# A change to a kernel

A Trainium2 kernel in raw Bass. Each change is traced through the code before it is run; then its result is given, and at the end why.

## The inputs

From the reference program:

~~~python
D_MODEL = 1024
BATCH = 1
SEQ = 512
DEPTH = 2
HEAD_DIM = 64
A_HEADS = 8
A_KV_HEADS = 2
B_HEADS = 8
B_KV_HEADS = 2
IDX_HEADS = 8
IDX_DIM = 64
WINDOW = 128
BLOCK = 128
TOPK_MAX = 256
ROPE_THETA = 10000.0
D_FF = ((-(-8 * D_MODEL // 3)) + 255) // 256 * 256
ALPHA = (2.0 * DEPTH) ** 0.25
BETA = (8.0 * DEPTH) ** -0.25
A_Q = A_HEADS * HEAD_DIM
A_KV = A_KV_HEADS * HEAD_DIM
B_Q = B_HEADS * HEAD_DIM
B_KV = B_KV_HEADS * HEAD_DIM
I_Q = IDX_HEADS * IDX_DIM
I_K = IDX_DIM
I_W = IDX_HEADS
_PIECES = [A_Q, A_KV, A_KV, B_Q, B_KV, B_KV, I_Q, I_K]
SPLITS = [int(v) for v in np.cumsum(_PIECES)]
D_IN = SPLITS[-1] + I_W
kernel_name = "hybrid_swa_sink_dsa_deepnorm_adaln"
_drawn_inputs = setup_inputs
def setup_inputs(seed: int = 0) -> dict:
    key = jax.random.key(seed)
    ks = jax.random.split(key, 20)
    f32 = jnp.float32
    nrm = lambda k, shape, s: jax.random.normal(k, shape, f32) * s
    x = nrm(ks[0], (BATCH, SEQ, D_MODEL), 1.0)
    c = nrm(ks[1], (BATCH, D_MODEL), 1.0)
    offset = jax.random.randint(ks[2], (BATCH, 1), 0, 1024, dtype=jnp.int32)
    positions = offset + jnp.arange(SEQ, dtype=jnp.int32)[None, :]
    w_ada = nrm(ks[3], (DEPTH, D_MODEL, 6 * D_MODEL), 0.5 * D_MODEL ** -0.5)
    b_ada = nrm(ks[4], (DEPTH, 6 * D_MODEL), 0.01)
    col_scale = np.ones((D_IN,), np.float32)
    col_scale[SPLITS[1]:SPLITS[2]] = BETA
    col_scale[SPLITS[4]:SPLITS[5]] = BETA
    w_in = nrm(ks[5], (DEPTH, D_MODEL, D_IN), D_MODEL ** -0.5) * jnp.asarray(col_scale)
    attn_sinks = nrm(ks[6], (DEPTH, A_HEADS), 1.0)
    g_a = 1.0 + nrm(ks[7], (DEPTH, A_Q), 0.02)
    g_b = 1.0 + nrm(ks[8], (DEPTH, B_Q), 0.02)
    w_o = nrm(ks[9], (DEPTH, A_Q + B_Q, D_MODEL), BETA * (A_Q + B_Q) ** -0.5)
    ln1_g = 1.0 + nrm(ks[10], (DEPTH, D_MODEL), 0.02)
    ln1_b = nrm(ks[11], (DEPTH, D_MODEL), 0.02)
    w_gate = nrm(ks[12], (DEPTH, D_MODEL, D_FF), D_MODEL ** -0.5)
    w_up = nrm(ks[13], (DEPTH, D_MODEL, D_FF), D_MODEL ** -0.5)
    w_down = nrm(ks[14], (DEPTH, D_FF, D_MODEL), BETA * D_FF ** -0.5)
    ln2_g = 1.0 + nrm(ks[15], (DEPTH, D_MODEL), 0.02)
    ln2_b = nrm(ks[16], (DEPTH, D_MODEL), 0.02)
    return {"x": x, "c": c, "positions": positions, "w_ada": w_ada, "b_ada": b_ada,
            "w_in": w_in, "attn_sinks": attn_sinks, "g_a": g_a, "g_b": g_b, "w_o": w_o,
            "ln1_g": ln1_g, "ln1_b": ln1_b, "w_gate": w_gate, "w_up": w_up, "w_down": w_down,
            "ln2_g": ln2_g, "ln2_b": ln2_b}
def setup_inputs(seed=0):
    import zlib
    import numpy as np
    out = dict(_drawn_inputs(seed))
    spreads = {}
    factors = {'attn_sinks': 4.013, 'g_a': 6.032, 'g_b': 5.72}
    for name, (base, spread) in spreads.items():
        noise = np.random.default_rng([zlib.crc32(name.encode()), seed]).standard_normal(out[name].shape)
        drawn = base * np.exp(spread * noise) if base else spread * noise
        out[name] = __import__('jax').numpy.asarray(drawn.astype(out[name].dtype))
    for name, factor in factors.items():
        out[name] = (out[name] * factor).astype(out[name].dtype)
    return out
~~~

## The kernel

This version passes the check below. Parts that the changes do not touch are left out, as marked.

~~~python
from contextlib import ExitStack
import numpy as np
import concourse.bass as bass
from concourse import mybir
F32 = mybir.dt.float32
F32R = mybir.dt.float32r
I32 = mybir.dt.int32
ALU = mybir.AluOpType
ACT = mybir.ActivationFunctionType
P = 128
D_MODEL, SEQ, DEPTH = 1024, 512, 2
HD = 64
HEADS = 8
KV_HEADS = 2
PAIRS = HEADS // KV_HEADS
# ... lines 16 to 20 left out
T = SEQ // P
KD = D_MODEL // P
HALF = D_MODEL // 2
FC = D_FF // P
FG = (12, FC - 12)
PW = 1024
CW = (512, 328, 512, 256, 512)
CK = (2, 2, 2, 4, 2)
CP = tuple(KD // k for k in CK)
C0P = tuple(sum(CP[:c]) for c in range(5))
WO_P = sum(CP)
GU_P = (WO_P + 8, WO_P + 8 + 2 * FG[0] + FG[0])
DN_P = (GU_P[0] + 2 * FG[0], GU_P[1] + 2 * FG[1])
NP = DN_P[1] + FG[1]
RING = 4
assert NP % RING == 0 and NP == 92 and D_MODEL == 1024 and SEQ == 512
PHASES = [(C0P[c], CP[c]) for c in range(5)] + [(WO_P, 4), (WO_P + 4, 4)]
for _g in range(2):
    PHASES += [(DN_P[_g], FG[_g] // 2), (DN_P[_g] + FG[_g] // 2, FG[_g] // 2)]
WO0, WO1, DN00, DN01, DN10, DN11 = range(5, 11)
BANKS = {0: 0, 1: 4, 2: 0, 3: 0, WO0: 0, WO1: 4, DN00: 0, DN01: 4, DN10: 4, DN11: 0}
GU_BANK = (4, 0)
UNITS = [("A", t) for t in range(T)] + [("B", 0), ("B", 1), ("B", 3), ("B", 2)]
IDX_TILES = (3, 2, 1)
# ... lines 45 to 50 left out
PT_RING = 4
# ... lines 52 to 62 left out
AFFINE_AT = (0, 8, 18, 28)
EARLY_ROUNDS = 1
ROUND_TILES = {5 * n // 2: (IDX_TILES if n < 4 else (3, 1)) for n in range(TOPK // 8 - EARLY_ROUNDS)}
# ... lines 66 to 71 stand in the diff
def keys_of(unit):
    kind, t = unit
    lo = max(t - 1, 0) * P if kind == "A" else 0
    return lo, (t + 1) * P
def build_trunk(nc, x, c_col, positions, inv_freq, weights, w_ada, b_ada, ln_col, ln_row, sinks, g_col, out):
    with ExitStack() as ctx:
        def sb(name, shape, dt=F32, on=ctx):
            return on.enter_context(nc.sbuf_tensor(name, shape, dt))
        def sem(name):
            return ctx.enter_context(nc.semaphore(name))
        bank = [ctx.enter_context(nc.psum_tensor(f"bank{i}", [P, 512], F32)) for i in range(8)]
        w_raw = sb("w_raw", [P, RING, PW])
        w_hi = sb("w_hi", [P, RING, PW], F32R)
        w_lo = sb("w_lo", [P, RING, PW], F32R)
        xs = sb("xs", [P, T, D_MODEL])
        hT_hi = sb("hT_hi", [P, KD, SEQ], F32R)
        hT_lo = sb("hT_lo", [P, KD, SEQ], F32R)
        scratch = sb("scratch", [P, PW])
        ada_w = sb("ada_w", [P, RING, PW])
        ada_acc = sb("ada_acc", [P, 2, PW])
        gt_row = sb("gt_row", [P, D_MODEL])
        g_row = sb("g_row", [P, D_MODEL])
        b_row = sb("b_row", [P, D_MODEL])
        ident = sb("ident", [P, P])
        ones = sb("ones", [P, P])
        band = sb("band", [P, 2 * P])
        cos_t = sb("cos_t", [P, T, HD])
        sin_t = sb("sin_t", [P, T, HD])
        cc = sb("cc", [P, 2, KD])
        modb = sb("modb", [P, 6 * DEPTH, KD])
# ... lines 102 to 105 left out
        nsink = sb("nsink", [P, DEPTH, HEADS])
# ... lines 107 to 118 left out
        with ExitStack() as att:
            pq = sb("pq", [P, 2, T, 512], on=att)
            pk = sb("pk", [P, T, 256], on=att)
# ... lines 122 to 124 left out
            qT = sb("qT", [P, 2, PAIRS, SEQ], on=att)
            kiT = sb("kiT", [P, SEQ], on=att)
            kT = sb("kT", [P, 2, KV_HEADS, SEQ], on=att)
            scores = sb("scores", [P, SC_W], on=att)
            pT = sb("pT", [P, PT_RING, 512], on=att)
# ... lines 130 to 135 stand in the diff
            silu_g = sb("silu_g", [P, 2, SEQ], on=ffn)
# ... lines 137 to 143 stand in the diff
        row_in = sem("row_in")
        c_in = sem("c_in")
        out_ready = sem("out_ready")
        out_done = sem("out_done")
        consts = sem("consts")
# ... lines 149 to 151 left out
        piece_used = sem("piece_used")
        tile_done = sem("tile_done")
# ... lines 154 to 157 left out
        h_hi = sem("h_hi")
        h_lo = sem("h_lo")
# ... lines 160 to 189 left out
        z_done = sem("z_done")
        xhat_ready = sem("xhat_ready")
        affine_done = sem("affine_done")
        gate_read = sem("gate_read")
        gu_ready = sem("gu_ready")
# ... lines 195 to 200 stand in the diff
        gt_spread = sem("gt_spread")
        gt_taken = sem("gt_taken")
        dve_step = sem("dve_step")
        rope_angle = sem("rope_angle")
        rope_table = sem("rope_table")
# ... lines 206 to 209 left out
        def gained(p):
            l, j = p // NP, (p % NP - WO_P) % 4
            return [(slice(kk * 512, (kk + 1) * 512), gcol[:, l, j // 2, (2 * j + kk) % 4:(2 * j + kk) % 4 + 1])
                    for kk in range(2)]
        def slot(l, p):
            return (l * NP + p) % RING
        def place(q, t):
            return WO0_ORDER.index(t) if q == WO0 else t
        def wait_phase(eng, l, q, t):
            if place(q, t) < T - 1:
                eng.wait_ge(tile_done, l * 33 + 3 * q + place(q, t) + 1)
            else:
                eng.wait_ge(piece_used, used(l, PHASES[q][0] + PHASES[q][1] - 1))
        def dve_chunks(stage, t):
# ... lines 224 to 229 stand in the diff
            return 20 * l + 4 * c + t + 1
        def at_roped(l, c, t):
            return (12 * l if c % 2 == 0 else 8 * l) + 4 * (c // 2) + t + 1
# ... lines 233 to 236 left out
        def at_z(l, q, t):
            return 24 * l + 4 * (q - WO0) + t + 1
# ... lines 239 to 251 left out
        def wait_pT(eng, l, u, h):
            flat = [(a, b) for a in range(8) for b in range(HEADS) if (a, b) <= (u, h)]
            n_dve = sum(on_dve(a, b) for a, b in flat)
            if on_dve(u, h):
                eng.wait_ge(pT_dve, l * dve_heads + n_dve)
            else:
                eng.wait_ge(pT_act, l * (64 - dve_heads) + len(flat) - n_dve)
        def back(u, h, n):
# ... lines 260 to 267 left out
        def rotate(engine, c, t):
# ... lines 269 to 272 left out
            engine.tensor_tensor(b[:, :, 0:n], v[:, :, n:HD], over_heads(sin_t, 0, n), ALU.mult)
            engine.tensor_tensor(b[:, :, n:HD], v[:, :, 0:n], over_heads(sin_t, n, HD), ALU.mult)
            return engine.tensor_tensor(a, v, over_heads(cos_t, 0, HD), ALU.mult)
        def rotate_sum(engine, c, t):
            _, (v, a, b) = rope_views(c, t)
            return engine.tensor_tensor(v, a, b, ALU.add)
        block = ctx.enter_context(nc.Block())
# ... lines 280 to 292 stand in the diff
                    sp.dma_start(w_raw[:, s, :], weights[i * RING + s]).then_inc(raw_in[s], 16)
            for t in range(T):
                for half in range(2):
                    sp.wait_ge(out_ready, 2 * t + half + 1)
                    cols = slice(half * HALF, (half + 1) * HALF)
                    sp.dma_start(out[t][:, cols], xs[:, t, cols]).then_inc(out_done, 16)
            sp.wait_ge(out_done, 16 * 2 * T)
        @block.gpsimd
        def _(pool):
            fetched = [2 * KD]
# ... lines 303 to 310 stand in the diff
                n = rs_index(l, r)
                pool.wait_ge(rs_asked, n + 1)
                nc.gpsimd.tensor_tensor(rs_out[:, n:n + 1], rs_in[:, n:n + 1], minus_half[:], ALU.pow)\
                    .then_inc(rs_done, 1)
            def rope(l, c, t):
                pool.wait_ge(proj_evac, at_chunk(l, c, t))
                if at_roped(l, c, t) > 1:
                    pool.wait_ge(roped, at_roped(l, c, t) - 1)
                rotate(nc.gpsimd, c, t).then_inc(rotated, 1)
                pool.wait_ge(rotated, at_roped(l, c, t))
                rotate_sum(nc.gpsimd, c, t).then_inc(roped, 1)
            def gain(l, j):
                p = l * NP + WO_P + j
                pool.wait_ge(raw_in[p % RING], 16 * (p // RING + 1))
                for cols, g in gained(p):
                    m = nc.gpsimd.tensor_scalar(w_raw[:, p % RING, cols], w_raw[:, p % RING, cols], g, None, ALU.mult)
                m.then_inc(weight_gained, 1)
            def gained_low_half(l, j):
# ... lines 329 to 331 left out
                nc.gpsimd.tensor_tensor(w_lo[:, p % RING, :], w_raw[:, p % RING, :],
                                        w_hi[:, p % RING, :].bitcast(F32), ALU.subtract).then_inc(lo_ready, 1)
            def affine(stage, t):
                pool.wait_ge(row_in, 32 * stage)
                pool.wait_ge(x_transposed, at_tile(stage, t))
# ... lines 337 to 345 left out
            def ln_rows(stage):
                if stage > 1:
                    pool.wait_ge(affine_done, at_tile(stage - 2, T - 1))
                pool.dma_start(g_row[:], ln_row[stage - 1, 0:1, :].to_broadcast([P, D_MODEL])).then_inc(row_in, 16)
                pool.dma_start(b_row[:], ln_row[stage - 1, 1:2, :].to_broadcast([P, D_MODEL])).then_inc(row_in, 16)
            nc.gpsimd.memset(minus_half[:], -0.5).then_inc(pool_step, 1)
            nc.gpsimd.memset(ident[:], 0.0).then_inc(pool_step, 1)
            nc.gpsimd.memset(band[:], 0.0).then_inc(pool_step, 1)
            nc.gpsimd.memset(ones[:], 1.0).then_inc(consts, 1)
            pool.wait_ge(pool_step, 3)
            nc.gpsimd.affine_select(out=ident[:], in_=ident[:], compare_op=ALU.not_equal, fill=1.0, base=0,
                                    pattern=[[-1, P]], channel_multiplier=1).then_inc(consts, 1)
            nc.gpsimd.affine_select(out=band[:, 0:P], in_=band[:, 0:P], compare_op=ALU.is_ge, fill=NEG, base=-1,
# ... lines 359 to 364 stand in the diff
                    pool.wait_ge(tables_ready, 1)
                for t in range(T):
                    rope(l, 0, t)
# ... lines 368 to 370 left out
                for g in range(KV_HEADS):
                    other = slice((1 - g) * HD, (2 - g) * HD)
                    nc.gpsimd.memset(kT[other, :, g, :], 0.0).then_inc(keys_zeroed, 1)
                    pool.wait_ge(keys_zeroed, 2 * l + g + 1)
                if l == 0:
                    ada_fetch(ASIDE_FROM + RING)
                    pool.wait_ge(small_in, 16 * 6)
# ... lines 378 to 395 left out
                if l == 0:
                    base = 5 * KD + RING
                    with pool.Fori(0, FG[0] // 2) as i:
                        for j in range(KD):
                            pool.wait_ge(ada_used, i * KD + (base + j - RING + 1))
                            pool.dma_start(ada_w[:, j % RING, :], w_ada[i + (base + j) // KD, (base + j) % KD])\
                                .then_inc(ada_in[j % RING], 16)
# ... lines 403 to 408 left out
        def _(pe):
            nc.tensor.sem_inc(piece_used, RING)
            def wait_piece(l, p):
                pe.wait_ge(hi_ready, converted(l, p))
                pe.wait_ge(lo_ready, converted(l, p))
            def split_product(dst, a_hi, a_lo, b_hi, b_lo, first, last):
                pe.matmul(dst, a_hi, b_hi, start=first, stop=False)
                pe.matmul(dst, a_hi, b_lo, start=False, stop=False)
                return pe.matmul(dst, a_lo, b_hi, start=False, stop=last)
            def transpose_x(stage, t, b0):
                if stage == 0:
                    pe.wait_ge(x_in[t], 16)
                    pe.wait_ge(consts, 4)
                else:
                    pe.wait_ge(xhat_ready, at_tile(stage - 1, t))
                if t >= 2:
                    pe.wait_ge(h_scaled_dve, scaled_dve(stage, t - 2))
                    pe.wait_ge(h_scaled_act, at_tile(stage, t - 2))
                for k in range(KD):
                    m = pe.transpose(bank[b0 + 2 * (t % 2) + k // 4][:, (k % 4) * P:(k % 4 + 1) * P],
# ... lines 429 to 441 stand in the diff
                    m = pe.matmul(bank[b + half][:], ones[:], scratch[:, half * 512:(half + 1) * 512],
                                  start=True, stop=True)
                m.then_inc(gt_spread, 1)
            def accumulate(l, q, j0, j1, a_hi, a_lo, nk, width, wait_tile):
                p0, n = PHASES[q]
                for j in range(j0, j1):
                    wait_piece(l, p0 + j)
                    s = slot(l, p0 + j)
                    for t in range(T):
                        if j == 0:
                            wait_tile(t)
                        rows = slice(t * P, (t + 1) * P)
# ... lines 454 to 459 left out
                        if t == T - 1:
                            m.then_inc(piece_used, 1)
                        elif j == n - 1:
                            m.then_inc(tile_done, 1)
            def finish_tile(l, q, t, a_hi, a_lo, wait_tile):
                p0, n = PHASES[q]
                rows = slice(t * P, (t + 1) * P)
                if n == 4:
                    wait_tile(t)
                for j in range(n - 4, n):
                    if t == 0:
                        wait_piece(l, p0 + j)
                    s = slot(l, p0 + j)
                    for kk in range(2):
                        k = 2 * j + kk
                        cols = slice(kk * 512, (kk + 1) * 512)
                        m = split_product(bank[BANKS[q] + t][:], a_hi[:, k, rows], a_lo[:, k, rows],
                                          w_hi[:, s, cols], w_lo[:, s, cols], k == 0, k == 2 * n - 1)
                    if t == T - 1:
                        m.then_inc(piece_used, 1)
                if t < T - 1:
# ... lines 481 to 506 stand in the diff
                def wait_tile(t):
                    if c == 1:
                        pe.wait_ge(h_scaled_dve, scaled_dve(2 * l, T - 1))
                        pe.wait_ge(h_scaled_act, at_tile(2 * l, T - 1))
                    else:
                        pe.wait_ge(proj_evac, at_chunk(l, (None, None, 0, 2, 3)[c], t))
                accumulate(l, c, j0, j1, hT_hi, hT_lo, CK[c], CW[c], wait_tile)
            def finish_queries(l, t):
                p0, n = PHASES[2]
                rows = slice(t * P, (t + 1) * P)
                for j in range(2, n):
                    if t == 0:
                        wait_piece(l, p0 + j)
# ... lines 520 to 525 left out
                    if t == T - 1:
                        m.then_inc(piece_used, 1)
                if t < T - 1:
                    m.then_inc(tile_done, 1)
            def project_keys(l, j, tiles):
                p = PHASES[3][0] + j
                s = slot(l, p)
                for t in tiles:
# ... lines 534 to 537 left out
                    rows = slice(t * P, (t + 1) * P)
# ... lines 539 to 646 left out
            def project_qb(l, t, j):
# ... lines 648 to 652 left out
                rows = slice(t * P, (t + 1) * P)
# ... lines 654 to 663 left out
            def out_first(l, t):
                p0, n = PHASES[WO0]
# ... lines 666 to 670 left out
                rows = slice(t * P, (t + 1) * P)
# ... lines 672 to 745 left out
            def down(l, g, half):
                q = DN00 + 2 * g + half
                last = (g, half) == (1, 1)
                def wait_tile(t):
                    if half == 0 and t == 0:
                        pe.wait_ge(gu_lo_ready, gu_before(l, g) + FG[g])
                    if q == DN00 and t == 0:
                        pe.wait_ge(h_scaled_dve, scaled_dve(2 * l + 1, T - 1))
                        pe.wait_ge(h_scaled_act, at_tile(2 * l + 1, T - 1))
                        pe.wait_ge(z_done, at_z(l, WO0, T - 1))
# ... lines 756 to 760 left out
                    elif q == DN10:
                        pe.wait_ge(z_done, at_z(l, DN01, t))
# ... lines 763 to 769 left out
                if not last:
                    accumulate(l, q, 2 if q == DN00 else 0, PHASES[q][1], gu_hi, gu_lo, 2, 512, wait_tile)
                    return
                accumulate(l, q, 0, PHASES[q][1] - 4, gu_hi, gu_lo, 2, 512, wait_tile)
                for t in range(T):
# ... lines 775 to 782 stand in the diff
                project_first(l)
                project(l, 1, 0, 4)
                project(l, 2, 0, 1)
# ... lines 786 to 825 left out
                for t in range(T):
                    finish_tile(l, WO1, t, hT_hi, hT_lo, wait_wo1)
                    if t == 0:
                        pe.wait_ge(z_done, at_z(l, WO0, T - 1))
# ... lines 830 to 838 left out
        def _(act):
            conv = [0]
            def convert(l, upto):
                while conv[0] < min(l * NP + upto, DEPTH * NP):
                    p = conv[0]
                    if WO_P <= p % NP < WO_P + 8:
                        act.wait_ge(weight_gained, 8 * l + p % NP - WO_P + 1)
                    else:
                        act.wait_ge(raw_in[p % RING], 16 * (p // RING + 1))
                    act.wait_ge(piece_used, p + 1)
                    nc.scalar.activation(w_hi[:, p % RING, :], w_raw[:, p % RING, :], ACT.Copy).then_inc(hi_ready, 1)
                    conv[0] += 1
# ... lines 851 to 866 stand in the diff
                m.then_inc(h_scaled_act, 1)
                convert(stage // 2, upto)
# ... lines 869 to 875 stand in the diff
                if c in (0, 2, 4):
                    if l > 0 and c == 0:
                        act.wait_ge(qk_transposed, at_chunk(l - 1, 4, t))
                    elif l > 0 and c == 2:
                        act.wait_ge(p_transposed, 64 * l)
                    nc.scalar.activation(pq[:, (c // 2) % 2, t, :], src[:], ACT.Copy).then_inc(proj_evac, 1)
                elif c == 1:
                    if l > 0:
                        act.wait_ge(qk_transposed, at_chunk(l - 1, 3, t))
                    for d in range(2):
                        nc.scalar.activation(pk[:, t, d * HD:(d + 1) * HD], src[:, 0:HD], ACT.Copy)
# ... lines 887 to 889 left out
                    nc.scalar.activation(wi[:, t, :], src[:, HD + 2 * P:HD + 2 * P + HEADS], ACT.Copy,
                                         scale=HEADS ** -0.5 * HD ** -0.5).then_inc(proj_evac, 1)
                else:
# ... lines 893 to 895 left out
                    nc.scalar.activation(v_a[:, t, P:P + HD], src[:, P:P + HD], ACT.Copy).then_inc(proj_evac, 1)
# ... lines 897 to 903 left out
            def copy_keys(l, c):
# ... lines 905 to 907 left out
                for g in range(KV_HEADS):
                    half = slice(g * HD, (g + 1) * HD)
                    nc.scalar.activation(kT[half, c // 2, g, :], bank[5 if c == 1 else 0][half, :], ACT.Copy)\
                        .then_inc(qk_ready, 1 if (c, g) == (1, 0) else 2)
            def relu(l, i, h):
                act.wait_ge(idx_scored, 24 * l + 8 * i + h + 1)
                part = index_bank(h)[:, 0:(IDX_TILES[i] + 1) * P]
# ... lines 915 to 968 left out
            def feed(l, g):
                p0 = GU_P[g]
                f0 = gu_before(l, g)
                s0 = slot(l, p0)
                with act.Fori(0, FG[g] // 2) as i:
                    for f in range(2):
                        act.wait_ge(piece_used, i * 4 + used(l, p0 + 2 * f))
                        nc.scalar.activation(silu_g[:, f, :], bank[GU_BANK[g] + 2 * f][:], ACT.Silu)\
                            .then_inc(gate_read, 1)
                        for j in (2 * f + 4, 2 * f + 5):
                            s = (s0 + j) % RING
                            act.wait_ge(raw_in[s], i * 16 + 16 * ((l * NP + p0 + j) // RING + 1))
                            act.wait_ge(piece_used, i * 4 + (l * NP + p0 + j + 1))
                            nc.scalar.activation(w_hi[:, s, :], w_raw[:, s, :], ACT.Copy).then_inc(hi_ready, 1)
                        act.wait_ge(gu_ready, i * 2 + (f0 + f + 1 + 2))
                        nc.scalar.activation(gu_hi[:, bass.ds(i * 2 + f, 1), :], gu[:, f:f + 1, :], ACT.Copy)\
# ... lines 985 to 1007 stand in the diff
                convert(l, C0P[3] + 1)
                copy_keys(l, 1)
                for n in range(6):
                    for h in range(4):
                        relu(l, n // 2, 4 * (n % 2) + h)
                    if n == 0:
                        convert(l, C0P[3] + 2)
                    elif n <= T:
                        evacuate(l, 2, n - 1)
                convert(l, C0P[4] + 3)
# ... lines 1018 to 1042 left out
        def _(dve):
# ... lines 1044 to 1046 left out
            def step(ins):
                steps[0] += 1
                ins.then_inc(dve_step, 1)
                dve.wait_ge(dve_step, steps[0])
            def convert(l, upto):
                while conv[0] < min(l * NP + upto, DEPTH * NP):
                    p = conv[0]
                    dve.wait_ge(hi_ready, p + 1)
                    if WO_P + 4 <= p % NP < WO_P + 8:
                        dve.wait_ge(weight_gained, 8 * l + p % NP - WO_P + 1)
                        dve.wait_ge(lo_ready, p)
                    nc.vector.tensor_tensor(w_lo[:, p % RING, :], w_raw[:, p % RING, :],
                                            w_hi[:, p % RING, :].bitcast(F32), ALU.subtract).then_inc(lo_ready, 1)
                    conv[0] += 1
            def ada_group(g, k0=0, k1=KD):
                for k in range(k0, k1):
                    n = g * KD + k
# ... lines 1064 to 1074 stand in the diff
                    nc.vector.tensor_scalar(ada_acc[:, g % 2, :], ada_w[:, n % RING, :], cc[:, 1, 0:1], None,
                                            ALU.mult).then_inc(ada_used, 1)
                else:
                    nc.vector.scalar_tensor_tensor(out=ada_acc[:, g % 2, :], in0=ada_w[:, n % RING, :],
                                                   scalar=cc[:, 1, k:k + 1], in1=ada_acc[:, g % 2, :],
                                                   op0=ALU.mult, op1=ALU.add).then_inc(ada_used, 1)
            def take_mod(g, b, c0=0):
                dve.wait_ge(mod_reduced, g + 1)
                nc.vector.tensor_tensor(mod[:, g, :], bank[b][:, c0:c0 + KD], modb[:, g, :], ALU.add)\
                    .then_inc(mod_taken, 1)
                dve.wait_ge(mod_taken, g + 1)
# ... lines 1086 to 1095 left out
            def gate_diagonal(l, which):
# ... lines 1097 to 1099 left out
                else:
                    dve.wait_ge(h_lo, at_tile(2 * l + 1, T - 1))
                step(nc.vector.tensor_scalar(mod[:, g, :], mod[:, g, :], 1.0, None, ALU.add))
                nc.vector.tensor_tensor(scratch[:].rearrange("p (k s) -> p k s", k=KD),
                                        ident[:].unsqueeze(1).to_broadcast([P, KD, P]),
                                        mod[:, g, :].unsqueeze(2).to_broadcast([P, KD, P]), ALU.mult)\
                    .then_inc(gt_diag, 1)
            def take_gate(l, which, b):
                dve.wait_ge(gt_spread, 2 * l + which + 1)
                for half in range(2):
                    m = nc.vector.tensor_copy(gt_row[:, half * 512:(half + 1) * 512], bank[b + half][:])
                m.then_inc(gt_taken, 1)
# ... lines 1112 to 1122 stand in the diff
                m.then_inc(h_scaled_dve, 1)
# ... lines 1124 to 1130 stand in the diff
                if at_roped(l, c, t) > 1:
                    dve.wait_ge(roped_dve, at_roped(l, c, t) - 1)
                step(rotate(nc.vector, c, t))
                rotate_sum(nc.vector, c, t).then_inc(roped_dve, 1)
            def add_index_head(l, i, h):
# ... lines 1136 to 1139 left out
                part = index_bank(h)[:, 0:w]
                sc = scores[:, SC_AT[t]:SC_AT[t] + w]
                weight = wi[:, t, h:h + 1]
                if h == 0:
                    nc.vector.tensor_scalar(sc, part, weight, None, ALU.mult).then_inc(idx_acc, 1)
# ... lines 1145 to 1205 left out
            def norm_y(l, u):
# ... lines 1207 to 1209 left out
                total = rowsum[:, b, :]
                if kind == "A":
                    dve.wait_ge(sink_exp, 4 * l + u + 1)
                    step(nc.vector.tensor_tensor(es[:, b, :], rowsum[:, b, :], es[:, b, :], ALU.add))
                    total = es[:, b, :]
# ... lines 1215 to 1234 left out
            def residual(l, q, t, first):
                half = (q - WO0) % 2
# ... lines 1237 to 1303 left out
            def rope_tables():
                two_pi = 2.0 * np.pi
                c1 = np.float32(np.round(two_pi * 2 ** 8) / 2 ** 8)
                c2 = np.float32(np.round((two_pi - float(c1)) * 2 ** 20) / 2 ** 20)
                c3 = np.float32(two_pi - float(c1) - float(c2))
                magic = 1.5 * 2 ** 23
                pos_f = top8[:, 0, 0:T]
                step(nc.vector.tensor_copy(pos_f, angles[:, 0, 32:36].bitcast(I32)))
                ang = angles[:, 0, 64:192]
                for t in range(T):
                    m = nc.vector.tensor_scalar(ang[:, t * 32:(t + 1) * 32], angles[:, 0, 0:32],
                                                pos_f[:, t:t + 1], None, ALU.mult)
                step(m)
                turns = angles[:, 0, 192:448]
                nc.vector.tensor_scalar(turns[:, 0:128], ang, 1.0 / two_pi, None, ALU.mult)
                step(nc.vector.tensor_scalar(turns[:, 128:256], ang, 1.0 / two_pi, 0.25, ALU.mult, ALU.add))
                step(nc.vector.tensor_scalar(turns, turns, magic, None, ALU.add))
                step(nc.vector.tensor_scalar(turns, turns, -magic, None, ALU.add))
                r = angles[:, 1, 0:256]
                for i in range(2):
                    m = nc.vector.scalar_tensor_tensor(out=r[:, i * 128:(i + 1) * 128],
                                                       in0=turns[:, i * 128:(i + 1) * 128], scalar=-float(c1),
                                                       in1=ang, op0=ALU.mult, op1=ALU.add)
                step(m)
                for c in (c2, c3):
                    step(nc.vector.scalar_tensor_tensor(out=r, in0=turns, scalar=-float(c), in1=r,
                                                        op0=ALU.mult, op1=ALU.add))
                step(nc.vector.tensor_scalar(r[:, 128:256], r[:, 128:256], float(np.float32(np.pi / 2)), None,
                                             ALU.add))
                pi = float(np.nextafter(np.float32(np.pi), np.float32(0)))
                nc.vector.tensor_scalar(r, r, pi, -pi, ALU.min, ALU.max).then_inc(rope_angle, 1)
            def rope_signs():
                dve.wait_ge(rope_table, 2)
                s = angles[:, 1, 0:128].rearrange("p (t d) -> p t d", t=T)
                c = angles[:, 1, 128:256].rearrange("p (t d) -> p t d", t=T)
                nc.vector.tensor_scalar(sin_t[:, :, 0:32], s, -1.0, None, ALU.mult)
                nc.vector.tensor_copy(sin_t[:, :, 32:64], s)
                nc.vector.tensor_copy(cos_t[:, :, 0:32], c)
                nc.vector.tensor_copy(cos_t[:, :, 32:64], c).then_inc(tables_ready, 1)
                dve.wait_ge(tables_ready, 1)
# ... lines 1344 to 1367 left out
            def feed(l, g):
                p0 = GU_P[g]
# ... lines 1370 to 1377 left out
                def ada_pieces(i, k0, k1):
                    for k in range(k0, k1):
# ... lines 1380 to 1384 left out
                        else:
                            dve.wait_ge(ada_used, i * KD + n)
# ... lines 1387 to 1389 left out
                        m.then_inc(ada_used, 1)
                with dve.Fori(0, FG[g] // 2) as i:
                    for f in range(2):
# ... lines 1393 to 1395 left out
                        dve.wait_ge(piece_used, i * 4 + used(l, p0 + 2 * f + 1))
                        dve.wait_ge(gate_read, i * 2 + (f0 + f + 1 + 2))
                        nc.vector.tensor_tensor(gu[:, f, :], bank[GU_BANK[g] + 2 * f + 1][:], silu_g[:, f, :],
                                                ALU.mult).then_inc(gu_ready, 1)
# ... lines 1400 to 1405 left out
                    if with_ada:
                        dve.wait_ge(mod_reduced, i + 6)
                        nc.vector.tensor_tensor(mod[:, bass.ds(i + 5, 1), :],
                                                bank[0][:, 0:KD].unsqueeze(1),
                                                modb[:, bass.ds(i + 5, 1), :], ALU.add).then_inc(mod_taken, 1)
                if with_ada:
                    dve.wait_ge(mod_taken, 5 + FG[0] // 2)
# ... lines 1413 to 1439 stand in the diff
                convert(l, C0P[2] + 2)
                if l == 0:
                    ada_group(3, 2, 4)
                for t in range(T):
                    rope(l, 1, t)
                convert(l, C0P[3])
                for n in range(6):
                    for h in range(4):
                        add_index_head(l, n // 2, 4 * (n % 2) + h)
                    if n < 2:
                        convert(l, C0P[3] + n + 1)
# ... lines 1451 to 1521 left out
    for half in range(2):
        cols = slice(half * HALF, (half + 1) * HALF)
# ... lines 1524 to 1543 left out
def kernel(x, c, positions, w_ada, b_ada, w_in, attn_sinks, g_a, g_b, w_o,
# ... lines 1545 to 1554 left out
    rows = np.stack([np.stack([g, b]) for l in range(DEPTH)
                     for g, b in ((ln1_g[l], ln1_b[l]), (ln2_g[l], ln2_b[l]))])
    before = np.concatenate([np.stack([one, zero])[None], rows[:-1]])
# ... lines 1558 to 1580 left out
~~~

## The check

Each version is built for the chip and then run in the instruction-level simulator with its race detector on. The run must end, and the outputs must be finite and agree with the reference within bounds. A version can fail by a data race, a semaphore race, a deadlock, NaN or inf, wrong values, a read of memory that it has not written, or a refusal by the build. The simulator fills memory that was never written with NaN and refuses most reads of bytes that still belong to an earlier tile. The race detector takes semaphore waits and drains, with what follows from them, as order. Queue order serves between TensorE's matmuls and transposes, except in the row-tile case below; on another engine it does not order a compute instruction's write after an earlier compute instruction's read, whatever the distance. It also counts as data races, when nothing orders them, two engines on one PSUM bank and 32-partition quadrant, reads included; two matmuls from different row tiles of one tiling mode into one bank and quadrant; and two Pool instructions in which different Q7 cores both read or both write the same 16 partitions, the cores being counted from each operand's start partition. A wait on an engine's compute instruction covers its earlier compute instructions. Most reads of SBUF or PSUM bytes last written under another tensor's name are refused, padding included.

## Change 1, to the kernel above

~~~diff
--- before.py
+++ after.py
@@ -66,6 +66,8 @@
 ROUND_TILES.update({42 + n: (2,) for n in range(TOPK // 8 - EARLY_ROUNDS - 4)})
 MASKS_AT = {37: (3, 1), 54: (2,)}
 SH1, SC1, GT1, SH2, SC2, GT2 = range(6)
+SUM_FIRST = ((1, 3, 5, 7), (8, 9, 10))
+VECTOR_FIRST = ((0, 2, 4, 6), (11, 12, 13, 14, 15))
 TAKEN = -3.3e38
 CUT = -3.1e38
 NEG = -1.0e38
@@ -130,6 +132,14 @@
         prob = pq[:, 1]
         y = gt_row[:].rearrange("p (b n) -> p b n", b=2)
         angles = pq[:, 1, 0:2]
+        queries = qT[:].rearrange("p a b s -> p (a b s)")
+        keys = kT[:].rearrange("p a b s -> p (a b s)")
+        first_ada = [ada_w[:, n, :] for n in range(RING)]
+        first_ada += [queries[:, n * PW:(n + 1) * PW] for n in range(4)]
+        first_ada += [keys[:, n * PW:(n + 1) * PW] for n in range(2)]
+        first_ada += [pT[:, 2 * n:2 * n + 2, :].rearrange("p a s -> p (a s)") for n in range(2)]
+        first_ada += [pq[:, 0, 2 * n:2 * n + 2, :].rearrange("p a s -> p (a s)") for n in range(2)]
+        first_ada += [pk[:].rearrange("p t n -> p (t n)"), g_row[:]]
         with ExitStack() as ffn:
             gu_hi = sb("gu_hi", [P, FG[0], SEQ], F32R, on=ffn)
             gu_lo = sb("gu_lo", [P, FG[0], SEQ], F32R, on=ffn)
@@ -137,7 +147,7 @@
             gu = sb("gu", [P, 2, SEQ], on=ffn)
             ztmp = sb("ztmp", [P, HALF], on=ffn)
         raw_in = [sem(f"raw_in{i}") for i in range(RING)]
-        ada_first_in = [sem(f"ada_first_in{i}") for i in range(RING)]
+        ada_first_in = [sem(f"ada_first_in{i}") for i in range(2 * KD)]
         ada_in = [sem(f"ada_in{i}") for i in range(RING)]
         x_in = [sem(f"x_in{i}") for i in range(T)]
         small_in = sem("small_in")
@@ -195,6 +205,9 @@
         gu_hi_ready = sem("gu_hi_ready")
         gu_lo_ready = sem("gu_lo_ready")
         ada_used = sem("ada_used")
+        ada_half = sem("ada_half")
+        ada_scaled = sem("ada_scaled")
+        ada_summed = sem("ada_summed")
         mod_taken = sem("mod_taken")
         mod_reduced = sem("mod_reduced")
         gt_diag = sem("gt_diag")
@@ -224,6 +237,13 @@
             return 0 if stage > 0 and t < 2 else 4
         def scaled_dve(stage, t):
             return t + 1 if stage == 0 else T + 2 * (stage - 1) + max(t - 1, 0)
+        def h_part(stage, t):
+            return gt_row if stage == 0 and t % 2 else scratch
+        def parts_free(eng, stage, t):
+            back = 2 if stage == 0 else 1
+            if stage > 0 or t >= back:
+                eng.wait_ge(h_hi, at_tile(stage, t) - back)
+                eng.wait_ge(h_lo, at_tile(stage, t) - back)
         def at_tile(stage, t):
             return T * stage + t + 1
         def at_chunk(l, c, t):
@@ -280,13 +300,19 @@
         @block.sync
         def _(sp):
             for n in range(2 * KD):
-                if n >= RING:
-                    sp.wait_ge(ada_used, n - RING + 1)
-                sp.dma_start(ada_w[:, n % RING, :], w_ada[n // KD, n % KD]).then_inc(ada_first_in[n % RING], 16)
-            for t in range(T):
+                sp.dma_start(first_ada[n], w_ada[n // KD, n % KD]).then_inc(ada_first_in[n], 16)
+            def load_x(t):
                 sp.dma_start(xs[:, t, :], x[t]).then_inc(x_in[t], 16)
-            for s in range(RING):
+            def load_w(s):
                 sp.dma_start(w_raw[:, s, :], weights[s]).then_inc(raw_in[s], 16)
+            load_x(0)
+            load_w(0)
+            load_w(1)
+            load_x(1)
+            load_w(2)
+            load_x(2)
+            load_w(3)
+            load_x(3)
             with sp.Fori(1, DEPTH * NP // RING) as i:
                 for s in range(RING):
                     sp.wait_ge(lo_ready, i * RING + (s - RING + 1))
@@ -303,8 +329,9 @@
             def ada_fetch(upto):
                 while fetched[0] < upto:
                     n = fetched[0]
-                    if n >= RING:
-                        pool.wait_ge(ada_used, n - RING + 1)
+                    pool.wait_ge(ada_used, n - RING + 1)
+                    if n < 2 * KD + RING:
+                        pool.wait_ge(mod_reduced, 2)
                     pool.dma_start(ada_w[:, n % RING, :], w_ada[n // KD, n % KD]).then_inc(ada_in[n % RING], 16)
                     fetched[0] += 1
             def rsqrt(l, r):
@@ -359,6 +386,16 @@
                                     pattern=[[1, P]], channel_multiplier=-1).then_inc(consts, 1)
             nc.gpsimd.affine_select(out=band[:, P:2 * P], in_=band[:, P:2 * P], compare_op=ALU.is_ge, fill=NEG,
                                     base=0, pattern=[[-1, P]], channel_multiplier=1).then_inc(consts, 1)
+            summed = 0
+            for g in range(2):
+                first, total = SUM_FIRST[g][:2]
+                for i, n in enumerate(SUM_FIRST[g][1:]):
+                    pool.wait_ge(ada_scaled, 4 * g + i + 2)
+                    if i > 0:
+                        pool.wait_ge(ada_summed, summed)
+                    nc.gpsimd.tensor_tensor(first_ada[total], first_ada[total], first_ada[n if i else first], ALU.add)\
+                        .then_inc(ada_summed, 1)
+                    summed += 1
             for l in range(DEPTH):
                 if l == 0:
                     ada_fetch(2 * KD + 4 + RING)
@@ -429,13 +466,31 @@
                                      xs[:, t, k * P:(k + 1) * P], ident[:])
                 m.then_inc(x_transposed, 1)
             def reduce_mod(g, b, c0=0):
-                if g == 0:
-                    pe.wait_ge(consts, 4)
                 pe.wait_ge(ada_used, (g + 1) * KD)
                 for k in range(KD):
                     m = pe.matmul(bank[b][:, c0 + k:c0 + k + 1], ada_acc[:, g % 2, k * P:(k + 1) * P], ones[:, 0:1],
                                   start=True, stop=True)
                 m.then_inc(mod_reduced, 1)
+            def first_mod(g, b):
+                def part(acc, first, last):
+                    for k in range(KD):
+                        m = pe.matmul(bank[b][:, k:k + 1], acc[:, k * P:(k + 1) * P], ones[:, 0:1],
+                                      start=first and k == 0, stop=last, skip_group_check=True)
+                    return m
+                for i in range(2):
+                    if i == g:
+                        pe.wait_ge(ada_half, (8, 18)[g])
+                        m = part(ada_acc[:, g, :], i == 0, i == 1)
+                    else:
+                        pe.wait_ge(ada_summed, (3, 5)[g])
+                        m = part(first_ada[SUM_FIRST[g][1]], i == 0, i == 1)
+                    if i == 1:
+                        m.then_inc(mod_reduced, 1)
+                    else:
+                        keep_clock(8)
+            def keep_clock(count):
+                for n in range(count):
+                    pe.matmul(bank[7][:, 0:2 * P], ident[:], band[:], start=True, stop=True)
             def spread_gate(l, which, b):
                 pe.wait_ge(gt_diag, 2 * l + which + 1)
                 for half in range(2):
@@ -481,26 +536,36 @@
                     m.then_inc(tile_done, 1)
             def project_first(l):
                 p0, n = PHASES[0]
+                def block(t, j):
+                    s = slot(l, p0 + j)
+                    if t == 0:
+                        wait_piece(l, p0 + j)
+                    if j == 0:
+                        pe.wait_ge(h_lo, at_tile(2 * l, t))
+                        if l > 0:
+                            pe.wait_ge(z_done, at_z(l - 1, DN11, t))
+                    rows = slice(t * P, (t + 1) * P)
+                    for kk in range(CK[0]):
+                        k = j * CK[0] + kk
+                        cols = slice(kk * CW[0], (kk + 1) * CW[0])
+                        m = split_product(bank[BANKS[0] + t][:], hT_hi[:, k, rows], hT_lo[:, k, rows],
+                                          w_hi[:, s, cols], w_lo[:, s, cols], k == 0, k == KD - 1)
+                    if t == T - 1:
+                        m.then_inc(piece_used, 1)
+                    elif j == n - 1:
+                        m.then_inc(tile_done, 1)
                 for pair in range(2):
+                    if l == 0 and pair == 0:
+                        for t in range(2):
+                            for j in range(n - 1):
+                                block(t, j)
+                        transpose_x(0, T - 1, 4)
+                        for t in range(2):
+                            block(t, n - 1)
+                        continue
                     for j in range(n):
-                        s = slot(l, p0 + j)
-                        if pair == 0:
-                            wait_piece(l, p0 + j)
                         for t in (2 * pair, 2 * pair + 1):
-                            if j == 0:
-                                pe.wait_ge(h_lo, at_tile(2 * l, t))
-                                if l > 0:
-                                    pe.wait_ge(z_done, at_z(l - 1, DN11, t))
-                            rows = slice(t * P, (t + 1) * P)
-                            for kk in range(CK[0]):
-                                k = j * CK[0] + kk
-                                cols = slice(kk * CW[0], (kk + 1) * CW[0])
-                                m = split_product(bank[BANKS[0] + t][:], hT_hi[:, k, rows], hT_lo[:, k, rows],
-                                                  w_hi[:, s, cols], w_lo[:, s, cols], k == 0, k == KD - 1)
-                            if t == T - 1:
-                                m.then_inc(piece_used, 1)
-                            elif j == n - 1:
-                                m.then_inc(tile_done, 1)
+                            block(t, j)
                         if pair == 0 and j == 1:
                             transpose_x(2 * l, T - 1, 4)
             def project(l, c, j0, j1):
@@ -775,8 +840,10 @@
                     finish_tile(l, q, t, gu_hi, gu_lo, wait_tile)
                     if l + 1 < DEPTH and t > 0:
                         transpose_x(2 * l + 2, t - 1, 4)
-            reduce_mod(0, 0)
-            reduce_mod(1, 1)
+            pe.wait_ge(consts, 4)
+            first_mod(0, 2)
+            keep_clock(8)
+            first_mod(1, 3)
             for t in range(T - 1):
                 transpose_x(0, t, 4)
             for l in range(DEPTH):
@@ -851,16 +918,14 @@
             def build_h(stage, t, b0, upto):
                 act.wait_ge(coef_ready, stage + 1)
                 act.wait_ge(x_transposed, at_tile(stage, t))
-                if stage > 0 or t > 0:
-                    act.wait_ge(h_lo, at_tile(stage, t) - 1)
-                    act.wait_ge(h_hi, at_tile(stage, t) - 1)
+                parts_free(act, stage, t)
                 if t == 0 and stage % 2 == 1:
                     act.wait_ge(yT_lo, at_unit(stage // 2, 7))
                     act.wait_ge(gt_spread, 2 * (stage // 2) + 1)
                 elif t == 0 and stage > 0:
                     act.wait_ge(gt_spread, stage)
                 for k in range(dve_chunks(stage, t), KD):
-                    m = nc.scalar.activation(scratch[:, k * P:(k + 1) * P],
+                    m = nc.scalar.activation(h_part(stage, t)[:, k * P:(k + 1) * P],
                                              bank[b0 + 2 * (t % 2) + k // 4][:, (k % 4) * P:(k % 4 + 1) * P],
                                              ACT.Identity, scale=hcoef[:, stage, 0, k:k + 1],
                                              bias=hcoef[:, stage, 1, k:k + 1])
@@ -869,7 +934,8 @@
                 act.wait_ge(h_scaled_act, at_tile(stage, t))
                 act.wait_ge(h_scaled_dve, scaled_dve(stage, t))
                 nc.scalar.activation(hT_hi[:, :, t * P:(t + 1) * P],
-                                     scratch[:].rearrange("p (k s) -> p k s", k=KD), ACT.Copy).then_inc(h_hi, 1)
+                                     h_part(stage, t)[:].rearrange("p (k s) -> p k s", k=KD), ACT.Copy)\
+                    .then_inc(h_hi, 1)
             def evacuate(l, c, t):
                 wait_phase(act, l, c, t)
                 src = bank[QB_BANK if c == 4 else BANKS[c] + t]
@@ -985,23 +1051,33 @@
                             .then_inc(gu_hi_ready, 1)
                 conv[0] += 4 * (FG[g] // 2)
             act.dma_start(cc[:, 0, :], c_col).then_inc(c_in, 16)
-            act.wait_ge(c_in, 16)
-            nc.scalar.activation(cc[:, 1, :], cc[:, 0, :], ACT.Silu).then_inc(rope_table, 1)
             for dst, src in ((modb[:], b_ada), (lnc[:], ln_col), (gcol[:], g_col)):
                 act.dma_start(dst, src).then_inc(small_in, 16)
             act.dma_start(nsink[:], sinks.to_broadcast([P, DEPTH, HEADS])).then_inc(small_in, 16)
             act.dma_start(angles[:, 0, 0:32], inv_freq.to_broadcast([P, 32])).then_inc(small_in, 16)
             act.dma_start(angles[:, 0, 32:36].bitcast(I32), positions).then_inc(small_in, 16)
+            act.wait_ge(c_in, 16)
+            nc.scalar.activation(cc[:, 1, :], cc[:, 0, :], ACT.Silu).then_inc(rope_table, 1)
             nc.scalar.sem_inc(gate_read, 2)
-            act.wait_ge(rope_angle, 1)
-            nc.scalar.activation(angles[:, 1, 0:256], angles[:, 1, 0:256], ACT.Sin).then_inc(rope_table, 1)
+            act.wait_ge(rope_table, 1)
+            for n in SUM_FIRST[0] + SUM_FIRST[1]:
+                act.wait_ge(ada_first_in[n], 16)
+                nc.scalar.activation(first_ada[n], first_ada[n], ACT.Copy, scale=cc[:, 1, n % KD:n % KD + 1])\
+                    .then_inc(ada_scaled, 1)
+            convert(0, 1)
             for t in range(T):
-                build_h(0, t, 4, t + 1)
+                if t == T - 1:
+                    act.wait_ge(rope_angle, 1)
+                    nc.scalar.activation(angles[:, 1, 0:256], angles[:, 1, 0:256], ACT.Sin).then_inc(rope_table, 1)
+                build_h(0, t, 4, (0, 3, 4, 4)[t])
             for l in range(DEPTH):
                 for c in range(2):
-                    convert(l, C0P[c + 1] + 2)
+                    if c == 1:
+                        convert(l, C0P[2] + 2)
                     for t in range(T):
                         evacuate(l, c, t)
+                        if c == 0 and t == 1:
+                            convert(l, C0P[1] + 2)
                     convert(l, C0P[c + 1] + 3 + c)
                 for t in range(T):
                     copy_q(l, 0, t)
@@ -1064,11 +1140,23 @@
                     if k > 0:
                         dve.wait_ge(ada_used, n)
                     ada_piece(n, k, g)
+            def first_vector(g):
+                for i, n in enumerate(VECTOR_FIRST[g]):
+                    dve.wait_ge(ada_first_in[n], 16)
+                    for half in range(2):
+                        cols = slice(half * HALF, (half + 1) * HALF)
+                        done = 8 * g + 2 * i + half
+                        out = ada_acc[:, g, cols] if n == VECTOR_FIRST[g][-1] else bank[4 * g + half][:]
+                        c = cc[:, 1, n % KD:n % KD + 1]
+                        if i == 0:
+                            m = nc.vector.tensor_scalar(out, first_ada[n][:, cols], c, None, ALU.mult)
+                        else:
+                            dve.wait_ge(ada_half, done - 1)
+                            m = nc.vector.scalar_tensor_tensor(out=out, in0=first_ada[n][:, cols], scalar=c,
+                                                               in1=bank[4 * g + half][:], op0=ALU.mult, op1=ALU.add)
+                        m.then_inc(ada_half, 1)
             def ada_piece(n, k, g):
-                if n < 2 * KD:
-                    dve.wait_ge(ada_first_in[n % RING], 16 * (n // RING + 1))
-                else:
-                    dve.wait_ge(ada_in[n % RING], 16 * ((n - 2 * KD) // RING + 1))
+                dve.wait_ge(ada_in[n % RING], 16 * ((n - 2 * KD) // RING + 1))
                 if k == 0:
                     if g >= 2:
                         dve.wait_ge(mod_reduced, g - 1)
@@ -1112,11 +1200,9 @@
                 dve.wait_ge(gt_taken, 2 * l + which + 1)
             def scale_h(stage, t, b0):
                 dve.wait_ge(x_transposed, at_tile(stage, t))
-                if stage > 0 or t > 0:
-                    dve.wait_ge(h_hi, at_tile(stage, t) - 1)
-                    dve.wait_ge(h_lo, at_tile(stage, t) - 1)
+                parts_free(dve, stage, t)
                 for k in range(dve_chunks(stage, t)):
-                    m = nc.vector.tensor_scalar(scratch[:, k * P:(k + 1) * P],
+                    m = nc.vector.tensor_scalar(h_part(stage, t)[:, k * P:(k + 1) * P],
                                                 bank[b0 + 2 * (t % 2)][:, k * P:(k + 1) * P],
                                                 hcoef[:, stage, 0, k:k + 1], hcoef[:, stage, 1, k:k + 1],
                                                 ALU.mult, ALU.add)
@@ -1124,7 +1210,7 @@
             def split_h(stage, t):
                 dve.wait_ge(h_hi, at_tile(stage, t))
                 cols = slice(t * P, (t + 1) * P)
-                nc.vector.tensor_tensor(hT_lo[:, :, cols], scratch[:].rearrange("p (k s) -> p k s", k=KD),
+                nc.vector.tensor_tensor(hT_lo[:, :, cols], h_part(stage, t)[:].rearrange("p (k s) -> p k s", k=KD),
                                         hT_hi[:, :, cols].bitcast(F32), ALU.subtract).then_inc(h_lo, 1)
             def rope(l, c, t):
                 dve.wait_ge(proj_evac, at_chunk(l, c, t))
@@ -1413,27 +1499,30 @@
                 conv[0] += 4 * (FG[g] // 2)
             nc.vector.sem_inc(gu_ready, 2)
             dve.wait_ge(consts, 4)
+            nc.vector.sem_inc(ada_used, 2 * KD)
             dve.wait_ge(rope_table, 1)
-            ada_group(0)
-            ada_group(1)
-            dve.wait_ge(small_in, 16 * 6)
-            rope_tables()
-            step(nc.vector.tensor_scalar(nsink[:], nsink[:], -1.0, None, ALU.mult))
-            take_mod(0, 0)
-            take_mod(1, 1)
+            first_vector(0)
+            first_vector(1)
+            take_mod(0, 2)
+            take_mod(1, 3)
             h_coefficients(0)
             for t in range(T):
                 scale_h(0, t, 4)
-                convert(0, t + 1)
+                convert(0, 1)
                 split_h(0, t)
-                if t == 0:
-                    rope_signs()
+                convert(0, (3, 4, 4, 4)[t])
+                if t == 1:
+                    dve.wait_ge(small_in, 16 * 6)
+                    rope_tables()
+                    step(nc.vector.tensor_scalar(nsink[:], nsink[:], -1.0, None, ALU.mult))
+            rope_signs()
             for l in range(DEPTH):
                 convert(l, 4)
                 if l == 0:
                     ada_group(2, 0, 4)
-                    convert(l, 5)
-                    ada_group(2, 4, KD)
+                    for k in range(4):
+                        convert(l, C0P[1] + k + 1)
+                        ada_group(2, k + 4, k + 5)
                 convert(l, C0P[2] + 1)
                 if l == 0:
                     ada_group(3, 0, 2)
~~~

### Trace

1. Hunks in order.
- Constants: `SUM_FIRST`, `VECTOR_FIRST` split the first 16 w_ada pieces between ACT/Pool and DVE.
- `first_ada`: 16 views over `ada_w`, `qT`, `kT`, `pT`, `pq`, `pk`, `g_row`.
- Semaphores: 16 `ada_first_in`; new `ada_half`, `ada_scaled`, `ada_summed`.
- `h_part`, `parts_free`: odd tiles of stage 0 use `gt_row`.
- sync: 16 loads without waits; x and weight loads interleaved.
- Pool: `ada_fetch` waits `mod_reduced` 2; new adds.
- PE: `first_mod` (banks 2, 3), `keep_clock` (bank 7), reordered `project_first`.
- ACT: `build_h` buffers, small DMAs before the `c_in` wait, scaling copies, later Sin, moved converts.
- DVE: `first_vector` (banks 0, 1, 4, 5), `scale_h`/`split_h` buffers, changed prologue, with the `small_in` wait moved into the tile loop.

2. Do the views hold 16 separate pieces? `ada_w` gives 4 of 1024. `qT` has 2*4*512 = 4096 floats, giving 4. `kT` has 2048, giving 2. `pT` has 2048, giving 2. `pq[:, 0]` gives 2, `pk` gives 1 (4*256), `g_row` gives 1. The total is 16 with indices 0 to 15. SUM sets {1,3,5,7,8,9,10} and VECTOR sets {0,2,4,6,11..15} cover each once. Closed.

3. Pool sums. g=0: first=1, total=3. Trip i=0 waits `ada_scaled` 2 and adds piece 1 to 3. Trip i=1 waits 3 and `ada_summed` 1, then adds 5. Trip i=2 waits 4 and adds 7, so `ada_summed` is 3. g=1: first=8, total=9; trip 0 waits 4+0+2 = 6, trip 1 waits 7 and `ada_summed` 4 and adds piece 10, ending at 5. ACT raises `ada_scaled` in exactly the order 1,3,5,7,8,9,10. PE's waits `(3, 5)[g]` agree.

4. `first_vector`. g=0 has four pieces, so 8 increments; g=1 has five, so 10 more, total 18, as `(8, 18)[g]`. At g=0, i=1, half=0, `done` is 2 and the wait is for 1, which is the write of bank 0 by i=0. At g=1, i=4, half=1, `done` is 17 and the wait is for 16, the increment of i=3, half=1. The last output goes to `ada_acc[:, g]`. Each operation has one PSUM input at most, which the Trainium skill's PSUM page allows, with fp32 writes. Legal.

5. `first_mod`. Does the second half accumulate? Only k=0 of the first part has `start`, clearing the bits of bank 2 or 3; columns 1 to 7 then find clear bits and overwrite, and the second part adds, as the PSUM page states for `first_mm`. `keep_clock` stays in bank 7 and cannot clear them. It reads `ident` and `band` after `pe.wait_ge(consts, 4)`. Banks 4 and 5, used by DVE at g=1, are next written by `transpose_x(0, 0, 4)`, which follows PE's wait for `ada_half` 18. Closed.

6. Reuse of the borrowed buffers. Pool's first `ada_fetch` takes n=16 to 19 and waits `mod_reduced` 2, which follows all DVE, ACT and Pool uses and PE's reads. The later Pool memsets of `kT` follow it too. The DVE `sem_inc(ada_used, 2 * KD)` supplies the 16 increments that `ada_used` had from the first groups; n=20 then waits 17, the first piece of group 2. `ada_in` for n=16 needs 16. Closed.

7. Tile buffers. Stage 0, t=2: `parts_free` waits h_hi and h_lo at 3-2 = 1, which is tile 0, the previous owner of `scratch`. t=3 waits for 2, tile 1 in `gt_row`. Stage 1, t=0 waits for 5-1 = 4. Closed.

8. Is there a cycle in the new prologue? DVE at t=0 runs `convert(0, 1)`, needing hi_ready 1, given by ACT's `convert(0, 1)` before its loop. Then `convert(0, 3)` needs hi_ready 3, which ACT gives in `build_h(0, 1, 4, 3)` before it waits for DVE's tile 1. That ACT step needs x_transposed 2, and PE transposes tiles 0 and 1 without scale waits. PE's t=2 transpose needs `h_scaled_dve` 1, already done. At t=3 ACT waits `rope_angle`, raised by DVE at t=1; tile 3's transpose follows `block(t, j)` for j up to 2, needing three converted pieces and h_lo 2. ACT's `convert(0, 6)` after evacuating tile 1 needs `piece_used` 6, i.e. pieces 0 and 1 used, reached by pair 1 after h_lo 4. No cycle in the printed lines.

9. The moved wait. Formerly `dve.wait_ge(small_in, 16 * 6)` stood before `rope_tables()`, hence before `take_mod(0, 0)`. Now DVE runs `first_vector(0)`, `first_vector(1)`, `take_mod(0, 2)`, `take_mod(1, 3)`, `h_coefficients(0)`, then the loop, and waits `small_in` only at t == 1. `take_mod` reads `modb[:, g, :]`:
`nc.vector.tensor_tensor(mod[:, g, :], bank[b][:, c0:c0 + KD], modb[:, g, :], ALU.add)`.
`modb` is written by `act.dma_start(dst, src).then_inc(small_in, 16)`. Does anything else order that DMA before the read?

10. The only wait in `take_mod` ahead of the add is `dve.wait_ge(mod_reduced, g + 1)`. PE raises it after `consts` 4, `ada_half` and `ada_summed`. `ada_half` comes from DVE after `rope_table` 1 and `ada_first_in`. `ada_summed` comes from Pool after `ada_scaled`, which comes from ACT after `c_in`, `rope_table` and `ada_first_in`. None includes `small_in`. Pool's printed `small_in` wait lies after its adds, in the layer loop.

11. Could ACT's `act.wait_ge(c_in, 16)` cover it, as the `modb` DMA is now issued before that wait? `c_in` belongs to the earlier `cc` DMA. The Trainium skill's DMA page says completion is not FIFO per issuing engine and that only the full semaphore count shows that a DMA's data landed. Issue before the wait therefore orders nothing. The DMA write and the DVE read of `modb` are unordered.

12. The body of `h_coefficients` is left out, so whether it waits for `lnc` is unseen; both `take_mod` calls come before it in any case. The reads of `angles` and `nsink` stay behind the moved wait and are safe.

13. Weighing: counts, views, PSUM banks and the prologue's progress close. The unordered pair on `modb` exists on every schedule. The small load would normally land well before the 16 large w_ada pieces are consumed, so values are likely right in the run, but no semaphore establishes it. The forecast is a data race between the ACT-issued `modb` load and DVE's `take_mod(0, 2)`.

Verdict before the run: it fails with a data race (chance of passing: 7 in 100).

### Result

The version failed with a data race.

~~~text
RaceCondition: Single-core race (core 0)
READ(modb) without proper synchronization with prior op WRITE(modb) that updates small_in to 16, but this READ only waited on small_in >= 0. The prior op is SDMA packets on HWDGE queue of Activation (qActDynamicHW) engines 0,1,2,3,4,5,6,7,8,9,10,11,12,13,14,15 (#1 on engine 0).
Prior Instruction I-6236 : ACT DMACopy out=[dt.float32@modb_set:[[96, 128], [1, 96]]] in=[dt.float32@in_b_ada_set:[[96, 128], [1, 96]]] queue=qActDynamicHW mode=Copy oob_is_err=True cce_op=AluOpType.bypass single_packet=False ant_dge_precooked=True  update:S[small_in]+=16
Current Instruction I-8079 : DVE TensorTensor wait:S[mod_reduced]>=1 out=[dt.float32@mod_set:[[96, 128], [1, 8]]] in=[dt.float32@bank2_set:[[512, 128], [1, 8]], dt.float32@modb_set:[[96, 128], [1, 8]]] op=AluOpType.add  update:S[mod_taken]++1
~~~

## Trying a fix

Steps 9 to 11 found this: DVE I-8079, `take_mod(0, 2)`, waits `mod_reduced` 1 and `small_in` 0, while ACT's I-6236 writes `modb`. The repair moves DVE's `small_in` 96 wait before both `take_mod` calls, after `first_vector`, which reads none of the small loads.

~~~diff
--- before.py
+++ after.py
@@ -1504,4 +1504,5 @@
             first_vector(0)
             first_vector(1)
+            dve.wait_ge(small_in, 16 * 6)
             take_mod(0, 2)
             take_mod(1, 3)
@@ -1513,5 +1514,4 @@
                 convert(0, (3, 4, 4, 4)[t])
                 if t == 1:
-                    dve.wait_ge(small_in, 16 * 6)
                     rope_tables()
                     step(nc.vector.tensor_scalar(nsink[:], nsink[:], -1.0, None, ALU.mult))
~~~

Six small loads raise `small_in` by 16 each, so 96 needs all of them landed. ACT issues them before its first wait, so the earlier DVE wait closes no cycle. It covers `modb` for both calls and, in DVE order, the later reads of `lnc`, `nsink` and `angles`. What remains is a second fault that this race hid, in the borrowed buffers, the semaphore counts or left-out lines; the trace found none. Chance of passing: 84 in 100.

The patched version failed with a data race.

~~~text
RaceCondition: Single-core race (core 0)
WRITE(scratch) without proper synchronization with prior op READ(scratch) which is DVE instruction #757, but this WRITE is only synchronized with DVE instructions through #756.
Prior Instruction I-9486 : DVE TensorTensor wait:S[h_hi]>=12 out=[dt.float32r@hT_lo_set+384:[[4096, 128], [512, 8], [1, 128]]] in=[dt.float32@scratch_set:[[1024, 128], [1, 1024]], dt.float32@hT_hi_set+384:[[4096, 128], [512, 8], [1, 128]]] op=AluOpType.subtract  update:S[h_lo]++1
Current Instruction I-479 :  PL TensorTensor wait:S[roped]>=12 out=[dt.float32@scratch_set+512:[[1024, 128], [64, 8], [1, 32]]] in=[dt.float32@pq_set+32:[[4096, 128], [64, 8], [1, 32]], dt.float32@sin_t_set:[[256, 128], [0, 8], [1, 32]]] op=AluOpType.mult 
~~~

### A second try, on top of the first

The first fault is gone; a second, which it hid, now shows. DVE's I-9486 waits `h_hi` 12, so it is `split_h(2, 3)` reading `scratch`. Pool's I-479 waits `roped` 12, so it is `rope(1, 0, 0)` writing there. Formerly ACT ran `convert(l, C0P[1] + 2)` before its c=0 evacuations; its `piece_used` waits followed the tile 3 matmuls and so `h_lo` 12. The change moved that convert behind `evacuate(l, c, 1)`. Now `proj_evac` 21 follows only tile 0, for which PE waits `h_lo` 9. In layer 0 `tables_ready`, raised after the tile loop, still covers the ropes. A repair has to put `split_h(2 * l, T - 1)` before Pool's first write; a Pool wait on `h_lo` does so and keeps the moved convert.

~~~diff
--- before.py
+++ after.py
@@ -401,4 +401,5 @@
                     ada_fetch(2 * KD + 4 + RING)
                     pool.wait_ge(tables_ready, 1)
+                pool.wait_ge(h_lo, at_tile(2 * l, T - 1))
                 for t in range(T):
                     rope(l, 0, t)
~~~

The wait is for 4 in layer 0 and 12 in layer 1. `h_lo` 12 follows the last DVE read of `scratch` and, through `h_hi`, the ACT read. The same order held through `proj_evac` before the change, so no printed line makes a cycle; the next `h_lo` increment is DVE's own and ordered. The risk is another dependence on the moved convert in left-out lines, such as memory shared by the attention and feed-forward tensors. Chance of passing: 83 in 100.

The patched version passed the check.

The pass confirms both waits together: no race on `modb` or `scratch` remained in the simulator; the patched version was not run on a chip. Both cure their faults. The second wait takes away only the overlap of Pool's first ropes of layer 1 with the last split, and that overlap was the race. By the printed waits, an ACT wait for the same `h_lo` count before `evacuate(l, 0, 0)` would also serve; it was not run. The second cause's "follows only tile 0" is false: `for t in (2 * pair, 2 * pair + 1):` puts tile 1's first block, behind `h_lo` 10, ahead of it.

## Why change 1 failed

A DMA's data has landed once its own full increment has arrived; by the Trainium skill's DMA page, completion is not FIFO per issuing engine. Before the change, the wait for all six small loads stood ahead of both `take_mod` calls. By that page a chip would be exposed too, since the add could read `modb` before it lands; wrong values were not run.

The second fault has its own rule: a buffer may be rewritten only after its last read, and a wait on other data serves only while a chain behind it includes that read. The evacuation behind Pool's first rope of layer 1 once carried such a chain, through ACT's convert and the use of a piece by all four tiles. Moving the convert broke it without changing a line of `rope`.

The trace in hindsight. The forecast was right about the first fault. Steps 9 to 11 decided it: the moved wait, the chain behind `mod_reduced` without `small_in`, and DMA completion order. The result settles that `c_in` does not cover the load.

The trace missed the second fault. Step 1 lists "moved converts", and no later step asks what their old place ordered. Step 7's "Closed" checks only the tiles of `h_part` against each other; Pool's rope also writes `scratch`, as the second run shows. The views of that rope are in left-out lines, but the moved convert and its `piece_used` waits are printed. Step 8 looks at the convert for progress only.

Step 6 is false in "takes n=16 to 19": `fetched` starts at 16 and `ada_fetch(2 * KD + 4 + RING)` runs to 24, so the call takes n=16 to 23, of which only 16 to 19 wait for `mod_reduced` 2. In step 13 the likely early landing of the small load is a guess, not run.

To carry over. When a prologue is reordered and a wait for DMA loads moves later, list every buffer those loads fill and check that each first read still follows that semaphore; a wait for an earlier DMA from the same engine does not stand in for it. When work that contains waits moves, such as a convert, also ask which later writes on other engines relied on those waits, in every layer.
